# A change to a kernel

A Trainium2 kernel in raw Bass. Each change is traced through the code before it is run; then its result is given, and at the end why.

## The inputs

From the reference program:

~~~python
D_MODEL = 1024
BATCH = 1
SEQ = 256
DEPTH = 2
CTX_LEN = 256
GRID_W = 64
GLA_HEADS = 4
GLA_KEY = D_MODEL // 2
GLA_VAL = D_MODEL
GLA_DK = GLA_KEY // GLA_HEADS
GLA_DV = GLA_VAL // GLA_HEADS
GLA_GATE_RANK = 16
GLA_TAU = 16.0
GLA_CHUNK = 64
MLA_HEADS = D_MODEL // 128
MLA_Q_RANK = 3 * D_MODEL // 8
MLA_KV_RANK = D_MODEL // 4
MLA_NOPE = 128
MLA_ROPE = 64
MLA_V = 128
MLA_SCALE = (MLA_NOPE + MLA_ROPE) ** -0.5
ROPE_F = MLA_ROPE // 4
ROPE_BASE = 10000.0
Q_BLOCK = 128
CONV_CH = D_MODEL
CONV_WIDTH = 31
D_FF = 128 * ((8 * D_MODEL // 3 + 127) // 128)
FFN_CONV_WIDTH = 3
DN_ALPHA = (2.0 * DEPTH) ** 0.25
DN_BETA = (8.0 * DEPTH) ** -0.25
NORM_EPS = 1e-6
IN_SPLITS = (GLA_KEY, GLA_KEY, GLA_VAL, GLA_VAL, GLA_GATE_RANK, GLA_GATE_RANK,
             MLA_Q_RANK, MLA_KV_RANK, MLA_ROPE, 2 * CONV_CH, 3 * D_MODEL)
N_IN = sum(IN_SPLITS)
N_MIXERS = 4
HEAD_DIM = 64
N_HEADS = D_MODEL // HEAD_DIM
ROT_DIM = HEAD_DIM // 4
ROPE_THETA = 500000.0
N_HEADS_DIL = 8
def setup_inputs(seed=0):
    out = dict(first_inputs(seed))
    for name, value in second_inputs(seed + 1).items():
        if name != "x":
            out[name + "_2"] = value
    return out
def setup_inputs(seed=0):
    import zlib
    import numpy as np
    out = dict(_drawn_inputs(seed))
    spreads = {}
    factors = {'ctx': 7.696,
     'c_ctx': 4.781,
     'b_ada': 5.178,
     'b_in': 8.0,
     'gla_wa_f': 8.0,
     'gla_ba_f': 8.0,
     'gla_wa_b': 8.0,
     'gla_ba_b': 8.0,
     'gla_norm_g': 8.0,
     'mla_q_norm': 8.0,
     'mla_kv_norm': 8.0,
     'mla_wuq': 8.0,
     'mla_wukv': 3.214,
     'mla_wo': 2.933,
     'conv_db': 8.0,
     'conv_ln_g': 8.0,
     'conv_ln_b': 8.0,
     'ffn_db': 8.0,
     'g_ple_2': 7.563}
    for name, (base, spread) in spreads.items():
        noise = np.random.default_rng([zlib.crc32(name.encode()), seed]).standard_normal(out[name].shape)
        drawn = base * np.exp(spread * noise) if base else spread * noise
        out[name] = __import__('jax').numpy.asarray(drawn.astype(out[name].dtype))
    for name, factor in factors.items():
        out[name] = (out[name] * factor).astype(out[name].dtype)
    return out
~~~

## The kernel

This version passes the check below. Parts that the changes do not touch are left out, as marked.

~~~python
import math
from contextlib import ExitStack
import numpy as np
import concourse.bass as bass
from concourse import mybir
F32 = mybir.dt.float32
F32R = mybir.dt.float32r
U8 = mybir.dt.uint8
I32 = mybir.dt.int32
ALU = mybir.AluOpType
ACT = mybir.ActivationFunctionType
AX = mybir.AxisListType.X
P = 128
D = 1024
KD = D // P
SEQ = 256
# ... lines 17 to 107 left out
class Plan:
# ... lines 109 to 112 left out
        self.strand, self.pool, self.turn = "gemm", None, {}
        self.on("gemm", *range(BANKS))
        self.first, self.count, self.chunk0 = {}, {}, {}
        self.units, self.unit_at, self.split_after = [], {}, {}
        self.narrow, self.narrow_done, self.narrow_first, self.narrow_after = [], [], {}, {}
# ... lines 118 to 121 left out
        self.first[name], self.count[name] = len(self.tile_at), n
# ... lines 123 to 130 left out
    def tiles(self, name, n):
        self.reserve(name, n)
        for j in range(n):
            self.place(self.first[name] + j)
# ... lines 135 to 158 left out
        self.narrow_first[name] = len(self.narrow)
# ... lines 160 to 180 left out
    def last(self, name):
        return self.first[name] + self.count[name] - 1
def build(nc, a, consts, late_consts, masks, const_at, out):
# ... lines 184 to 206 left out
    X, AH, AL, WH, WL, b_at = area(
# ... lines 208 to 223 left out
    XT, _ = area(g_at, ("token_rows", [P, 4, D]))
# ... lines 225 to 268 left out
    QK, V2, C2, PTK, P2, CS, SN, _ = area(
# ... lines 270 to 273 left out
    PW, _ = area(b_at + KD * 1024, ("ple_add", [P, KD, SEQ]))
# ... lines 275 to 284 left out
    RS, RSP, EPSC = GR[:, 0:SEQ], GR[:, SEQ:512], RSC[:, 2:3]
# ... lines 286 to 289 left out
    def unit_slot(u):
        first, branch, mix_out, up, late = (pl.unit_at[pl.first[name]] for name in ("co0.0", "co0.1", "wout0", "up0", "co1.0"))
# ... lines 292 to 342 left out
    pl = Plan()
# ... lines 344 to 353 left out
        pl.gemm(name, [(cols_chunk(w, c0), ends) for c0 in c0s], lambda i: split)
# ... lines 355 to 411 left out
    def window_tiles(l):
        win = W["w_in"][l].rearrange("(t p) n -> p t n", p=P)
        for items in window[l]:
            for what, *of in items:
# ... lines 416 to 418 left out
                elif what == "a":
                    m = of[0]
# ... lines 421 to 493 left out
    for l in range(2):
# ... lines 495 to 519 left out
        else:
            wd = W["w_in_dil_2"][0]
            pl.on("gemm", 0, 1, 2, 3)
            pl.narrow_gemm("dqk", [(cols_chunk(wd, g * 1536 + c), (1, 1)) for g in range(3)
# ... lines 524 to 544 left out
        pl.tiles(f"mpost{l}", 1)
        pl.tiles(f"fpre{l}", 1)
        wo = W["w_ff_out_2"][l].rearrange("(t p) n -> p t n", p=P)
        for h in range(2):
            pl.on("gemm", 0, 1, 2, 3)
# ... lines 550 to 562 stand in the diff
    pl.tiles("xout", 4)
    pe_done = {"gemm": nc.alloc_semaphore("pe_done"), "side": nc.alloc_semaphore("side_done")}
    bank_free = [nc.alloc_semaphore(f"bank_free{b}") for b in range(BANKS)]
    ring_in = [nc.alloc_semaphore(f"ring_in{s}") for s in range(RING)]
    events = {}
    def ev(name):
        if name not in events:
            events[name] = nc.alloc_semaphore(name)
        return events[name]
    def done(t):
        strand, count = pl.tile_at[t]
        return pe_done[strand], count
    def made(t):
        return pe_done[pl.tile_at[t][0]], 1
    def freed(t):
        return bank_free[pl.tile_bank[t]], pl.tile_use[t]
    def free(t):
        return bank_free[pl.tile_bank[t]], 1
    def bank(t, n0=0, n1=512):
        return PS[:, pl.tile_bank[t], n0:n1]
# ... lines 583 to 609 left out
    F, N = pl.first, pl.count
# ... lines 611 to 623 left out
        tiles = [("co", q) for q in range(2, 16)] + [("mo", m) for m in range(KD)]
# ... lines 625 to 632 left out
    core = ExitStack()
    block = core.enter_context(nc.Block())
    @block.sync
    def _(sp):
        for i, c in enumerate((a["c"][0], a["c_ctx"])):
            sp.dma_start(CT[:, i, :], c.rearrange("(t p) -> p t", p=P), allow_slow_non_contiguous=True).then_inc(ev("c_in"), 16)
        def small_loads(n):
            if n == 0:
                sp.dma_start(CN[:, :], consts).then_inc(ev("consts_in"), 16)
                for t in range(2):
                    sp.dma_start(XT[:, t, :], a["x"][0, t * P:(t + 1) * P, :]).then_inc(ev("tokens_in"), 16)
                    sp.dma_start(XT[:, 2 + t, :], a["ctx"][0, t * P:(t + 1) * P, :]).then_inc(ev("tokens_in"), 16)
            if n == pl.chunk0["gr0"] + 1:
                sp.dma_start(TD.rearrange("p a n -> p (a n)")[:, 0:masks.shape[1]], masks).then_inc(ev("masks_in"), 16)
            for l in range(2):
                if n == pl.chunk0[f"gr{l}"]:
                    if l:
                        sp.wait_ge(*done(pl.last("down0")))
                    sp.dma_start(BV[:, :], a["b_in"][l, C_V:C_V + D].partition_broadcast(P))\
                        .then_inc(ev("v_bias_in"), 16)
            if n == pl.chunk0["sqk"] + RING:
                sp.wait_ge(*done(pl.last("ln2_1")))
                sp.dma_start(C2[:, :], late_consts).then_inc(ev("late_in"), 16)
                sp.dma_start(CS[:, :].bitcast(I32), a["positions_2"][0].partition_broadcast(P))\
                    .then_inc(ev("late_in"), 16)
            for l in range(2):
                if n == (pl.chunk0["sqk"] + RING if l == 0 else pl.chunk0["ffin1.0"]):
                    if l:
                        sp.wait_ge(*done(F["pt0"]))
                    for t in range(2):
                        sp.dma_start(P2[:, t, :], a["p_2"][l, 0, t * P:(t + 1) * P, :]).then_inc(ev("ple_in"), 16)
        for n, loads in enumerate(pl.loads):
            small_loads(n)
            if n >= RING:
                if n - RING in pl.split_after:
                    sp.wait_ge(ev("w_lo"), pl.split_after[n - RING])
                elif n - RING in pl.narrow_after:
                    for v in range(pl.narrow_after[n - RING] - 2, pl.narrow_after[n - RING]):
                        sp.wait_ge(*low_made(v))
                else:
                    sp.wait_ge(pe_done["gemm"], pl.chunk_at[n - RING])
            for spec, src in loads:
                sp.dma_start(part(n, spec), src).then_inc(ring_in[n % RING], 16)
        for t in range(2):
            for h in range(2):
                sp.wait_ge(*freed(F["xout"] + 2 * t + h))
            sp.dma_start(out[0, t * P:(t + 1) * P, :], XT[:, t, :]).then_inc(ev("stored"), 16)
        sp.wait_ge(ev("stored"), 32)
    def narrow_weights(v):
        c, j = pl.narrow[v]
        _, kt, n = pl.loads[c][0][0]
        w = part(c, (0, kt, n))
        if kt == KD:
            return c, w[:, :, j * P:(j + 1) * P], KD
        half = (kt + 1) // 2
# ... lines 688 to 697 left out
    def _(pool):
# ... lines 699 to 715 left out
        pool.dma_start(XD, X[:, :, :].rearrange("p k n -> p (k n)")).then_inc(ev("x_saved"), 16)
        pool.wait_ge(ev("x_saved"), 16)
        pool.wait_ge(*done(pl.last("mo0.6")))
        pool.dma_start(X[:, :, :].rearrange("p k n -> p (k n)"), XD).then_inc(ev("x_back"), 16)
        pool.wait_ge(*done(pl.last("down0")))
# ... lines 721 to 723 left out
    def _(pe):
# ... lines 725 to 729 left out
        def parts(t, n, ready, tokens=None):
# ... lines 731 to 734 left out
            for tok in range(tokens or 1):
                for k in range(KD):
                    if ready:
                        ready(k)
                    for w, x in ((wh, AH), (wh, AL), (wl, AH)):
                        first, last = k == 0 and w is wh and x is AH, k == KD - 1 and w is wl
                        if tokens:
                            mm = pe.matmul(bank(t, tok * P, tok * P + P), x[:, k, tok * P:(tok + 1) * P], w[:, k, :],
                                           start=first, stop=last)
                        else:
                            mm = pe.matmul(bank(t, 0, n), w[:, k, :], x[:, k, 0:n], start=first, stop=last)
# ... lines 746 to 760 left out
        def value_rows(l):
            for c in range(4):
# ... lines 763 to 766 left out
                for half in range(2):
                    start_tile(t + half)
                    for j in range(2):
                        tok = slice((2 * half + j) * P, (2 * half + j + 1) * P)
# ... lines 771 to 829 left out
        def cols(name, kt, opnd, n, ready=None, after=lambda i: None, skip=0):
            c, t, seen = pl.chunk0[name] + skip // 2, F[name] + skip, 0
            while t <= pl.last(name):
# ... lines 833 to 872 left out
        def squares(t):
            ready = counter("squares", KD)
            def add(m):
                if m < 0:
                    return
                if m == 0:
                    start_tile(t)
                ready(m)
                mm = pe.matmul(bank(t, 0, SEQ), cn("ones"), SQ2[:, m, :], start=m == 0, stop=m == KD - 1)
                if m == KD - 1:
                    mm.then_inc(*made(t))
            return add
# ... lines 885 to 933 left out
        def narrow_down(l, ready):
            for m in range(KD):
# ... lines 936 to 938 left out
                for j in range(4):
                    v = pl.narrow_first[f"down{l}"] + 4 * m + j
                    pe.wait_ge(*low_made(v))
                    for i in range(narrow_weights(v)[2]):
                        if m == 0:
                            ready(k)
                        first, last = k == 0, k == FT1 - 1
# ... lines 946 to 954 left out
        def narrow_deep(name, half, ready, add=None):
            for m in range(KD):
                t = F[f"{name}.{half}"] + m
                start_tile(t)
                out = bank(t, 0, SEQ)
                for j in range(2):
                    v = pl.narrow_first[f"{name}.{half}"] + 2 * m + j
                    pe.wait_ge(*low_made(v))
                    for k in range(KD):
                        if m == 0:
                            ready(KD * j + k)
                        mm = thrice(out, v, k, HN[:, KD * j + k, :], j + k == 0, j == 1 and k == KD - 1)
                    mm.then_inc(*made(t))
                if add:
                    add(m - 1)
            if add:
                add(KD - 1)
# ... lines 972 to 1011 left out
        def turn(t, pairs):
            start_tile(t)
            for i, src in enumerate(pairs):
                mm = pe.transpose(bank(t, i * P, i * P + P), src, cn("ident"))
            mm.then_inc(*made(t))
# ... lines 1017 to 1025 left out
        def counter(name, n):
            n0 = counters.get(name, 0)
            counters[name] = n0 + n
            return lambda k: pe.wait_ge(ev(name), n0 + k + 1)
# ... lines 1030 to 1168 left out
        for l in range(2):
# ... lines 1170 to 1314 left out
            narrow_down(l, counter("ffn_h", FT1))
            last_added(F[f"ln2_{l}"], n, SQG if l else SQA)
        for l in range(2):
            if l == 0:
                run(narrow_cols("sqk", a_ready(), squares(F["mpre0"]), 3))
# ... lines 1320 to 1325 left out
                def logits(p):
# ... lines 1327 to 1329 left out
                    for j in range(2):
                        r = slice(64 * j, 64 * j + 64)
# ... lines 1332 to 1336 left out
                for p in range(9):
                    if p < 8:
                        t = F[f"sc{p}"]
                        start_tile(t)
                        counter("failures", 1)(0)
# ... lines 1342 to 1349 left out
                    if p:
                        t = F[f"so{p - 1}"]
                        start_tile(t)
                        counter("stick_exp", 1)(0)
# ... lines 1354 to 1364 left out
                add = squares(F["mpost0"])
                cols("b2out0", KD, B2, SEQ, lambda k: pe.wait_ge(*freed(F[f"so{k}"])), lambda i: add(i - 1))
            else:
                def rotated(i):
                    t = F["drot"] + i
                    start_tile(t)
                    pe.wait_ge(*freed(F["dqk"] + i))
                    pe.matmul(bank(t, 0, SEQ), cn("rot_partial"), QK[:, i, :], start=True, stop=True).then_inc(*made(t))
                for i, _ in enumerate(narrow_cols("dqk", a_ready(), squares(F["mpre1"]), 4)):
# ... lines 1374 to 1382 left out
                def dscores(u):
                    h, qt = u // 2, u % 2
                    r = slice(64 * (h % 2), 64 * (h % 2) + 64)
# ... lines 1386 to 1407 left out
                for u in range(17):
                    if u < 16:
                        counter("probs", 1)(0)
                        for jt in range(u % 2 + 1):
                            turn(F[f"d.t{u}"] + jt,
# ... lines 1413 to 1418 left out
                    pe.wait_ge(*freed(F[f"d.v{u}"]))
                add = squares(F["mpost1"])
                cols("b2out1", 4, B2, SEQ, None, lambda i: add(i - 1))
            add(KD - 1)
# ... lines 1423 to 1431 stand in the diff
            w = part(c, (0, 2, D))
            for m in range(KD):
                start_tile(t)
                for k in range(2):
                    mm = pe.matmul(bank(t, 0, SEQ), w[:, k, m * P:(m + 1) * P], PTK[:, k, :], start=k == 0, stop=k == 1)
# ... lines 1437 to 1446 stand in the diff
    def gla_parts(c, s, c0):
        return c[:, :, c0:c0 + SEQ].rearrange("p h (n w) -> p h n w", w=2 * s)
    def e_parts(n, s):
        return level_e(n).rearrange("p h (n w) -> p h n w", w=2 * s)
    def halves(d, s):
        return (slice(s, 2 * s), slice(0, s)) if d == 0 else (slice(0, s), slice(s, 2 * s))
    a_stages = ["m0", "f0", "m1", "f1", "s0", "t0", "u0", "s1", "t1", "u1"]
    a_before = [None, "mo0.6", "up0", "mo1.6", "up1", "sv", "ffin0.1", "pg0", "dv", "ffin1.1"]
    @block.scalar
    def _(act):
        def op(dst, src, f, inc, **kw):
            act.activation(dst, src, f, **kw).then_inc(*inc)
# ... lines 1459 to 1473 left out
        def split(u):
# ... lines 1475 to 1480 left out
            op(unit_parts(u)[0], w, ACT.Copy, (ev("w_hi"), 1))
# ... lines 1482 to 1488 left out
        def narrow(u, more=3):
            while n_narrow[0] <= u + more and narrow_near(n_narrow[0], u):
                v = n_narrow[0]
                n_narrow[0] += 1
                c, w, kn = narrow_weights(v)
                act.wait_ge(ring_in[c % RING], ring_count[c])
                if v >= 4:
                    act.wait_ge(pe_done["gemm"], pl.narrow_done[v - 4])
                op(NH[:, v % 4, 0:kn, :], w, ACT.Copy, (ev("narrow_hi"), 1))
        def square(m):
            op(SQ2[:, m, :], X[:, m, 0:SEQ], ACT.Square, (ev("squares"), 1))
        def high(g, m):
            op(AN[:, m, 0:SEQ], X[:, m, 0:SEQ], ACT.Copy, (ev("n_hi"), 1), scale=vec(g, m))
        def operand2(k, g, t, x_made, first):
            act.wait_ge(*done(pl.last(a_before[k])))
            for m in range(KD):
# ... lines 1505 to 1510 stand in the diff
            act.wait_ge(*done(t))
            own(x, bank(t, 0, SEQ), ACT.Ln, scale=1.0 / D, bias=EPSC)
            op(x, x, ACT.Exp, free(t), scale=-0.5)
        def ahead(t):
# ... lines 1515 to 1517 left out
        def modulated(dst, m, n_segs):
            for s in range(n_segs):
                i = slice(s * SEQ, (s + 1) * SEQ)
                ins = act.activation(dst[:, i], X[:, m, i], ACT.Identity, scale=GS[:, m, s:s + 1],
                                     bias=BS[:, m, s:s + 1])
            return ins
        def operand(k, l, what, n_segs):
            def one(m):
                if m == 0:
                    act.wait_ge(*done(pl.last(a_before[k])))
                modulated(AF[:, m, :], m, n_segs).then_inc(ev("operand_a"), 1)
            return one
        def operand_split(l):
            hi = AN[:, :, 0:SEQ] if l else AH
            def one(m):
                if m == 0:
                    act.wait_ge(*done(pl.last(a_before[2 * l + 1])))
# ... lines 1535 to 1538 left out
                op(hi[:, m, :], TD[:, m % 2, 0:toks(l)], ACT.Copy, (ev("a_hi"), 1))
# ... lines 1540 to 1548 left out
        def residual(name, l, what, n, sq, old, meanwhile={}):
            def square(m):
                act.wait_ge(ev("resid_sum"), x_sum[0] + m + 1)
                if m == 0 and old is not None:
                    act.wait_ge(*done(old))
                op(sq[:, m, 0:n], X[:, m, 0:n], ACT.Square, (ev("resid_sq"), 1))
            for m in range(KD):
# ... lines 1556 to 1561 left out
                for s in segs(l):
                    i = slice(s * SEQ, (s + 1) * SEQ)
                    ins = act.activation(TA[:, m % 2, i], bank(t, s * SEQ, (s + 1) * SEQ), ACT.Copy,
                                         scale=mod(l, what, m, s))
                ins.then_inc(*free(t))
                if m:
                    square(m - 1)
            square(KD - 1)
# ... lines 1570 to 1579 left out
        def rescale(l, g, b, m, n):
            op(X[:, m, 0:n], X[:, m, 0:n], ACT.Identity, (ev("x_ready"), 1), scale=vec(f"{g}{l}", m),
               bias=vec(f"{b}{l}", m))
        def scaled(l, g, b, n, then):
            root(TD[:, 3, 0:n])
            for m in range(KD):
                act.wait_ge(ev("normed"), normed[0] + 1)
                op(X[:, m, 0:n], X[:, m, 0:n], ACT.Identity, (ev("x_ready"), 1), scale=vec(f"{g}{l}", m),
# ... lines 1588 to 1602 left out
        def ada_rows(l, b):
# ... lines 1604 to 1609 left out
            for j in range(4):
                r = slice(32 * j, 32 * j + 2)
                ins = act.activation(AR[r, b % 4, :], bank(t, 0, P)[r, :], ACT.Copy)
# ... lines 1613 to 1630 left out
        def gla_item(l, what, of):
            if what == "ada":
                ada_slot()
            elif what == "g":
                m, t = of[0], F[f"conv{l}.{of[0]}"] + 1
# ... lines 1636 to 1643 left out
        def gla(l):
            n_steps = 16 * len(sets[l])
            def rectangles(l, c0, i):
                s, d = STEPS[i]
                for b in range(2):
# ... lines 1649 to 1653 left out
                    for g in range(0, P, 2 * s):
                        queries, keys = (slice(g + h.start, g + h.stop) for h in halves(d, s))
                        ins = act.activation(AT[keys, b, :, b * P + queries.start:b * P + queries.stop],
                                             src[keys, :, queries], ACT.Copy)
# ... lines 1658 to 1665 left out
            for n_step in range(n_steps):
# ... lines 1667 to 1684 left out
                if i == 15 and c0 == 0:
                    for d, cum in enumerate((CF, CB)):
                        act.wait_ge(*done(pl.last(f"ga{l}.{c0}.{12 + d}")))
# ... lines 1688 to 1704 left out
        for l in range(2):
            n = toks(l)
            if l == 0:
                act.wait_ge(*done(pl.last("vec")))
            else:
                act.wait_ge(*done(pl.last("down0")))
            act.wait_ge(ev("gate_w_in"), 96 * (l + 1))
            if l:
                act.wait_ge(*done(pl.last("ln2_0")))
            else:
                act.wait_ge(*done(pl.last("xin")))
# ... lines 1716 to 1753 left out
            act.wait_ge(*freed(pl.last(f"v{l}")))
# ... lines 1755 to 1786 left out
            def latent(m):
# ... lines 1788 to 1791 left out
                if m == 0:
                    act.wait_ge(*done(pl.last(f"gs{l}.0")))
# ... lines 1794 to 1853 left out
            def filler(name, q):
                if name == "mo":
                    if q == 0:
                        act.wait_ge(*done(pl.last(f"co{l}.7")))
# ... lines 1858 to 1863 left out
            def mla_high(h):
                for v in (u for u in range(n_units) if mla_unit(u)[0] == h):
                    act.wait_ge(*freed(F[f"m{l}.v{v}"]))
                op(mla_halves(l, h)[0], (B if l else QN)[:, h, 0:n], ACT.Copy, (ev("mla_hi"), 1))
            exps(0)
            exps(1)
            for u in range(0, n_units, 2):
                nk = 512 - sets[l][u // 16]
                for j in range(2):
# ... lines 1873 to 1876 left out
                    op(PT[:, j, 0:nk], bank(t, 0, nk), ACT.Copy, free(t))
# ... lines 1878 to 1889 left out
            for m in range(KD):
# ... lines 1891 to 1894 left out
                op(out_halves(l, m)[0], G[:, m, 0:n], ACT.Copy, (ev("out_hi"), 1))
            assert l or ada_seen[0] == 3 * len(ada_late)
            up, up1 = pl.unit_at.get(F[f"up{l}"]), pl.narrow_first["up1"]
# ... lines 1898 to 1902 left out
            residual(f"wout{l}", l, 2, n, SQB, pl.last(f"mo{l}.7"),
# ... lines 1904 to 1923 left out
            def hidden_high(m):
                act.wait_ge(ev("ffn_full"), FT1 * l + m + 1)
                op(H2N[:, m, 0:n], TD[:, 2 * (m % 2) + 1, 0:n], ACT.Copy, (ev("ffn_hi"), 1))
            for i in range(2 * FT1):
# ... lines 1928 to 1937 left out
                op(UP[:, 2 * half + m % 2, 0:len(segs(l)), 1:1 + SEQ],
                   bank(t, 0, n).rearrange("p (s n) -> p s n", n=SEQ), ACT.Copy, free(t))
# ... lines 1940 to 1954 left out
            if l == 0:
                down = pl.narrow_first["down0"]
# ... lines 1957 to 1963 left out
                residual(f"down{l}", l, 5, n, SQA, pl.last("up0"), {m: (lambda m=m: wide_weights(m)) for m in range(KD)})
# ... lines 1965 to 1968 left out
        resid2 = [0]
        act.wait_ge(ev("eps_set"), 1)
        def rows_scaled(name):
            for i in range(N[name]):
                t = F[name] + i
                narrow(pl.narrow_first[name] + 2 * i + 1, 2)
                act.wait_ge(*done(t))
                for k in range(2):
                    ins = act.activation(V2[:, k, i * 256:(i + 1) * 256], bank(t, k * 256, k * 256 + 256), ACT.Copy,
                                         scale=RSC[:, k:k + 1])
                ins.then_inc(*free(t))
        for l in range(2):
            def updated(m):
                act.wait_ge(ev("resid2"), resid2[0] + m + 1)
            if l == 0:
                down, queries = pl.narrow_first["down1"], pl.narrow_first["sqk"]
# ... lines 1985 to 1990 left out
                residual("down1", 1, 5, SEQ, SQG, pl.last("wout1"),
                         {m: (lambda m=m: down_weights(m)) for m in range(KD)})
                narrow(queries + 3, 0)
                def trunk(m):
                    if m == 0:
                        act.wait_ge(*done(pl.last(a_before[4])))
                        act.wait_ge(*freed(pl.last("ln2_1")))
                    high("mpre0", m)
                    square(m)
                scaled(1, "l2g", "l2b", SEQ, trunk)
                deviation2(RS, F["mpre0"])
                for i in range(16):
                    narrow(pl.narrow_first["sqk"] + i, 4 if i < 2 else 3)
                t = F["rc0"]
                act.wait_ge(*done(t))
                op(RSC[:, 0:2], bank(t, 0, 2), ACT.Copy, free(t))
# ... lines 2007 to 2017 left out
                for p in range(8):
                    if p + 1 < 8:
                        softplus(p + 1)
                    act.wait_ge(ev("stick_arg"), p + 1)
# ... lines 2022 to 2033 stand in the diff
                act.wait_ge(*freed(t))
                rows_scaled("dv")
                def dexp(u):
                    nk = 384 * (u % 2 + 1)
# ... lines 2038 to 2043 left out
                for u in range(16):
                    if u < 15:
                        dexp(u + 1)
                    for jt in range(u % 2 + 1):
                        t = F[f"d.t{u}"] + jt
                        act.wait_ge(*done(t))
# ... lines 2050 to 2056 stand in the diff
                    narrow(pl.narrow_first[f"ffin{l}.0"] + ahead2[m], 0)
                if m == KD - 1:
                    log_table()
                act.wait_ge(*done(t))
                if m == 0:
                    act.wait_ge(*freed(F[f"mpre{l}"]))
                    act.wait_ge(ev("resid2"), resid2[0])
# ... lines 2064 to 2069 stand in the diff
                for m in range(16):
                    narrow(pl.narrow_first[f"ffin{l}.{h}"] + m, 4)
                    act.wait_ge(*freed(F[f"ffin{l}.{h}"] + m))
                    if m == 0 and h:
                        act.wait_ge(pe_done["gemm"], pl.narrow_done[pl.narrow_first[f"ffout{l}.0"] + 15])
                    op(HN[:, m, 0:SEQ], TD[:, 2 + m % 2, 0:SEQ], ACT.Square, (ev("ff_hi"), 1))
                    op(TD[:, 2 + m % 2, 0:SEQ], TD[:, 2 + m % 2, 0:SEQ], ACT.Square, (ev("ff_full"), 1))
                def both(m):
                    t = F[f"ffout{l}.{h}"] + m
                    if h:
                        act.wait_ge(*freed(t))
                        op(SQ2[:, m, :], Y[:, m, :], ACT.Square, (ev("squares"), 1))
                    else:
                        act.wait_ge(*done(t))
                        if m == 0:
                            act.wait_ge(*done(F[f"fpre{l}"]))
                            act.wait_ge(ev("resid2"), resid2[0])
# ... lines 2087 to 2105 stand in the diff
                if m < KD - 1:
                    narrow(pl.narrow_first[f"pg{l}"] + m, 4)
                act.wait_ge(*freed(t))
                if m >= 2:
                    act.wait_ge(ev("resid2"), resid2[0] + m - 1)
                op(TA[:, 2 + m % 2, 0:SEQ], TA[:, m % 2, 0:SEQ], ACT.Sigmoid, (ev("ple_sig"), 1))
                if m >= 2 and l == 0:
                    if m == 2:
                        act.wait_ge(*freed(F["ple0"]))
                    square(m - 2)
            if l == 0:
                updated(6)
                square(6)
                act.wait_ge(*done(pl.last(a_before[7])))
                for m in range(KD - 1):
                    high("mpre1", m)
                log_table()
                updated(KD - 1)
                high("mpre1", KD - 1)
                square(KD - 1)
            resid2[0] += KD
# ... lines 2127 to 2133 stand in the diff
        def own(ins):
            n_own[0] += 1
            ins.then_inc(ev("dve_chain"), 1)
            dve.wait_ge(ev("dve_chain"), n_own[0])
        tt, stt, ts = dve.tensor_tensor, dve.scalar_tensor_tensor, dve.tensor_scalar
        def operand_a():
            for m in range(KD):
                dve.wait_ge(*freed(F["xin"] + m))
                for s in range(2):
                    i = slice(s * SEQ, (s + 1) * SEQ)
                    ins = ts(AF[:, m, i], X[:, m, i], mod(0, 1, m, s), mod(0, 0, m, s), ALU.mult, ALU.add)
# ... lines 2145 to 2170 left out
        def merge(name, n, first, kept=False):
            for m in range(KD):
# ... lines 2173 to 2175 left out
                dst = G if first else TD
                d = m if first else 0
# ... lines 2178 to 2180 left out
                if not first:
# ... lines 2182 to 2186 left out
        def narrow(u, more=3):
            while n_narrow[0] <= u + more and narrow_near(n_narrow[0], u):
                v = n_narrow[0]
                n_narrow[0] += 1
                _, w, kn = narrow_weights(v)
                dve.wait_ge(ev("narrow_hi"), v + 1)
                tt(NL[:, v % 4, 0:kn, :], w, NH[:, v % 4, 0:kn, :].bitcast(F32), ALU.subtract).then_inc(ev("narrow_lo"), 1)
# ... lines 2194 to 2210 left out
        def residual(name, n, sq, meanwhile=lambda m: None):
            def squares(m):
                r_sq[0] += 1
                if m:
                    dve.wait_ge(ev("resid_sq"), r_sq[0])
                    ins = tt(TD[:, 1, 0:n], sq[:, 0, 0:n] if m == 1 else TD[:, 1, 0:n], sq[:, m, 0:n], ALU.add)
                    if m < KD - 2:
                        own(ins)
                    else:
                        ins.then_inc(ev("ln_sum"), 1)
            if r_sum[0]:
                dve.wait_ge(ev("x_ready"), r_sum[0])
            for m in range(KD):
# ... lines 2224 to 2227 left out
                stt(X[:, m, 0:n], X[:, m, 0:n], ALPHA, TA[:, m % 2, 0:n], ALU.mult, ALU.add)\
                    .then_inc(ev("resid_sum"), 1)
                dve.wait_ge(ev("resid_sum"), r_sum[0])
                if 0 < m < KD - 1:
                    ins = tt(TD[:, 0, 0:n], X[:, 0, 0:n] if m == 1 else TD[:, 0, 0:n], X[:, m, 0:n], ALU.add)
# ... lines 2233 to 2236 left out
                if m:
                    squares(m - 1)
# ... lines 2239 to 2247 left out
        def layer_norm(t, n, then=lambda m: None):
            def centred(m):
                own(tt(X[:, m, 0:n], X[:, m, 0:n], TD[:, 2, 0:n], ALU.subtract))
# ... lines 2251 to 2254 left out
            for m in range(KD):
                if m >= 2:
                    centred(m)
                tt(X[:, m, 0:n], X[:, m, 0:n], TD[:, 3, 0:n], ALU.mult).then_inc(ev("normed"), 1)
# ... lines 2259 to 2275 left out
        for i in range(KD):
            t = F["xin"] + i
            dve.wait_ge(*done(t))
            dve.tensor_copy(X[:, i, :], bank(t)).then_inc(*free(t))
# ... lines 2280 to 2306 left out
        for l in range(2):
# ... lines 2308 to 2389 left out
            if l:
                dve.wait_ge(*done(pl.last("up0")))
# ... lines 2392 to 2432 left out
            def diff(n_step):
                c0, (s, d) = sets[l][n_step // 16], STEPS[n_step % 16]
                if n_step >= 4:
                    dve.wait_ge(*done(pl.last(f"ga{l}.{sets[l][(n_step - 4) // 16]}.{(n_step - 4) % 16}")))
# ... lines 2437 to 2640 left out
            up1 = pl.narrow_first["up1"]
# ... lines 2642 to 2700 left out
            else:
                down, up_last = pl.narrow_first["down0"], pl.unit_at[pl.last("up0")]
# ... lines 2703 to 2725 left out
            def down_weights(m):
                for j in range(4):
                    narrow(pl.narrow_first[f"down{l}"] + 4 * m + j, 4 if 4 * m + j < 28 else 0)
                if l and m == KD - 1:
                    narrow(pl.narrow_first["sqk"] + 2, 0)
# ... lines 2731 to 2734 left out
        resid2 = [0]
        n_operand = [0]
        def operand2(g, m):
            n_operand[0] += 1
            dve.wait_ge(ev("n_hi"), n_operand[0])
            stt(AN[:, m, SEQ:512], X[:, m, 0:SEQ], vec(g, m), AN[:, m, 0:SEQ].bitcast(F32), ALU.mult,
# ... lines 2741 to 2747 stand in the diff
                    dve.wait_ge(*freed(F[name] + m))
                    own(stt(TD[:, m % 2, 0:SEQ], Y[:, m, :], vec(g, m), RSP, ALU.mult, ALU.mult))
# ... lines 2750 to 2757 stand in the diff
                    operand2("mpre0", m)
                    if m == KD - 2:
                        narrow(pl.narrow_first["sqk"] + 3, 0)
                layer_norm(F["ln2_1"], SEQ, trunk)
            else:
                for m in range(KD):
                    operand2("mpre1", m)
            if l == 0:
                def queries(i):
                    t = F["sqk"] + i
                    narrow(pl.narrow_first["sqk"] + i, 4 if i < 2 else 3)
# ... lines 2769 to 2771 left out
                    tt(QK[:, i, :], bank(t, 0, SEQ), RS, ALU.mult).then_inc(*free(t))
# ... lines 2773 to 2795 left out
                for i in range(N["sv"]):
                    narrow(pl.narrow_first["sv"] + 2 * i + 1, 2)
# ... lines 2798 to 2811 left out
                def outputs(p):
                    t = F[f"so{p}"]
                    dve.wait_ge(*done(t))
                    if p == 0:
                        dve.wait_ge(*done(pl.last("wout1")))
# ... lines 2817 to 2825 left out
            else:
                def rotated(i):
                    rotate(F["drot"] + i, QK[:, i, :], CS[:, :], SN[:, :], "rope_d", i % 2)
                for i in range(24):
                    narrow(pl.narrow_first["dqk"] + i, 4 if i < 2 else 3)
                    if i == 0:
                        scale(F["mpre1"])
                        dve.wait_ge(ev("tables"), 2)
                        tt(SN[:, :], SN[:, :], RS, ALU.mult)
                        own(tt(CS[:, :], CS[:, :], RS, ALU.mult))
# ... lines 2836 to 2839 left out
                for i in range(N["dv"]):
                    narrow(pl.narrow_first["dv"] + 2 * i + 1, 2)
                def dmax(u):
# ... lines 2843 to 2846 left out
                    for jt in range(qt + 1):
                        t = F[f"d.s{u}"] + jt
                        c = slice(jt * 384, jt * 384 + 384)
# ... lines 2850 to 2856 left out
                def dvalue(u):
                    h, qt = u // 2, u % 2
                    t = F[f"d.v{u}"]
                    r = slice(64 * (h % 2), 64 * (h % 2) + 64)
# ... lines 2861 to 2864 left out
                for u in range(16):
# ... lines 2866 to 2869 left out
                       ALU.mult).then_inc(ev("probs"), 1)
                    if u + 2 < 16:
                        dmax(u + 2)
                    if u >= 2:
# ... lines 2874 to 2881 stand in the diff
                    dve.wait_ge(ev("ff_full"), FT2 * l + 16 * h + m + 1)
                    tt(HN[:, m, SEQ:512], TD[:, 2 + m % 2, 0:SEQ], HN[:, m, 0:SEQ].bitcast(F32),
                       ALU.subtract).then_inc(ev("ff_h"), 1)
                for m in range(16):
                    t = F[f"ffin{l}.{h}"] + m
                    x = TD[:, 2 + m % 2, 0:SEQ]
                    narrow(pl.narrow_first[f"ffin{l}.{h}"] + m, 3 if m else 4)
# ... lines 2889 to 2891 left out
                    if m >= 2:
                        dve.wait_ge(ev("ff_h"), FT2 * l + 16 * h + m - 1)
                    if m == 0 and h == 0:
                        scale(F[f"fpre{l}"])
                    stt(x, bank(t, 0, SEQ), 0.0, RS, ALU.max, ALU.mult).then_inc(*free(t))
                low_half(15)
                def both(m):
                    t = F[f"ffout{l}.1"] + m
                    dve.wait_ge(*done(t))
                    dve.wait_ge(*freed(F[f"ffout{l}.0"] + m))
                    tt(Y[:, m, :], bank(t, 0, SEQ), Y[:, m, :], ALU.add).then_inc(*free(t))
                for i in range(16):
                    narrow(pl.narrow_first[f"ffout{l}.{h}"] + i)
                    if h and i >= 2 and i % 2 == 0:
# ... lines 2906 to 2913 stand in the diff
                own(tt(TD[:, m % 2, 0:SEQ], PW[:, m, :], TA[:, 2 + m % 2, 0:SEQ], ALU.mult))
                resid2[0] += 1
                tt(X[:, m, 0:SEQ], X[:, m, 0:SEQ], TD[:, m % 2, 0:SEQ], ALU.add).then_inc(ev("resid2"), 1)
                dve.wait_ge(ev("resid2"), resid2[0])
            for m in range(KD):
                t = F[f"pg{l}"] + m
                if m == 0:
                    narrow(pl.narrow_first[f"pg{l}"], 4)
                dve.wait_ge(*done(t))
                if m == 0:
                    scale(F[f"ple{l}"])
                tt(TA[:, m % 2, 0:SEQ], bank(t, 0, SEQ), RS, ALU.mult).then_inc(*free(t))
                if m:
                    add_row(m - 1)
                    if m < KD - 1:
                        narrow(pl.narrow_first[f"pg{l}"] + m, 4)
# ... lines 2930 to 2954 left out
~~~

## The check

Each version is built for the chip and then run in the instruction-level simulator with its race detector on. The run must end, and the outputs must be finite and agree with the reference within bounds. A version can fail by a data race, a semaphore race, a deadlock, NaN or inf, wrong values, a read of memory that it has not written, or a refusal by the build. The simulator fills memory that was never written with NaN and refuses most reads of bytes that still belong to an earlier tile.

## Change 1, to the kernel above

~~~diff
--- before.py
+++ after.py
@@ -550,13 +550,14 @@
             pl.narrow_gemm(f"ffin{l}.{h}", [(cols_chunk(W["w_ff_in_2"][l], c), (1, 1))
                                             for c in range(h * 2048, h * 2048 + 2048, 256)], "cols")
             pl.on("gemm", 4, 5, 6)
+            if h:
+                pl.tiles(f"pt{l}", 1)
             pl.narrow_gemm(f"ffout{l}.{h}", [([((0, 16, P), wo[:, 16 * h:16 * h + 16, m * P:(m + 1) * P])],
                                               (0, 1)) for m in range(KD)], "cols")
         pl.on("side", 7)
         pl.tiles(f"fpost{l}", 1)
         pl.tiles(f"ple{l}", 1)
         pl.on("gemm", *range(7))
-        pl.tiles(f"pt{l}", 1)
         wp = W["w_ple_2"][l].rearrange("(t p) n -> p t n", p=P)
         pl.gemm(f"pw{l}", [([((0, 2, D), wp)], 8)])
         pl.narrow_gemm(f"pg{l}", [(cols_chunk(W["w_ple_gate_2"][l], c), (1, 1)) for c in range(0, D, 256)], "cols")
@@ -1423,9 +1424,9 @@
             run(narrow_cols(f"ffin{l}.0", a_ready(), squares(F[f"fpre{l}"]), 2))
             narrow_deep(f"ffout{l}", 0, counter("ff_h", 16))
             run(narrow_cols(f"ffin{l}.1"))
-            narrow_deep(f"ffout{l}", 1, counter("ff_h", 16), squares(F[f"fpost{l}"]))
             pe.wait_ge(ev("ple_in"), 32 * (l + 1))
             turn(F[f"pt{l}"], [P2[:, tok, j * P:(j + 1) * P] for j in range(2) for tok in range(2)])
+            narrow_deep(f"ffout{l}", 1, counter("ff_h", 16), squares(F[f"fpost{l}"]))
             c, t = pl.chunk0[f"pw{l}"], F[f"pw{l}"]
             arrived(c)
             pe.wait_ge(*freed(F[f"pt{l}"]))
@@ -1437,10 +1438,10 @@
                 mm.then_inc(*made(t))
                 t += 1
             run(narrow_cols(f"pg{l}", a_ready(), squares(F[f"ple{l}"])))
-        pe.wait_ge(ev("resid2"), 2 * 3 * KD)
-        for t in range(2):
-            for h in range(2):
-                turn(F["xout"] + 2 * t + h, [X[:, 4 * h + m, t * P:(t + 1) * P] for m in range(4)])
+        for h in range(2):
+            pe.wait_ge(ev("resid2"), 2 * 3 * KD - 4 * (1 - h))
+            for t in range(2):
+                turn(F["xout"] + 2 * h + t, [X[:, 4 * h + m, t * P:(t + 1) * P] for m in range(4)])
     def mod(l, what, m, s):
         i = 8 * what + m
         return MOD[:, l, i, s:s + 1]
@@ -1505,6 +1506,8 @@
                 x_made(m)
                 high(g, m)
                 square(m)
+                if m == 1:
+                    narrow(first, 3)
             narrow(first, 4)
             deviation2(RS, t)
         def deviation2(x, t):
@@ -2022,12 +2025,16 @@
                     x = XS[:, p % 2, :, :]
                     op(x, x, ACT.Exp, (ev("stick_exp"), 1))
             else:
-                deviation2(RS, F["mpre1"])
                 for i in range(24):
                     t = F["dqk"] + i
-                    narrow(pl.narrow_first["dqk"] + i, 4 if i < 2 else 3)
+                    if i >= 2:
+                        narrow(pl.narrow_first["dqk"] + i)
                     act.wait_ge(*done(t))
                     op(QK[:, i, :], bank(t, 0, SEQ), ACT.Copy, free(t))
+                    if i < 2:
+                        narrow(pl.narrow_first["dqk"] + i, 4)
+                    if i == 1:
+                        deviation2(RS, F["mpre1"])
                 t = F["rc1"]
                 act.wait_ge(*done(t))
                 op(RSC[:, 0:2], bank(t, 0, 2), ACT.Copy, free(t))
@@ -2050,7 +2057,7 @@
                         if u >= 2:
                             act.wait_ge(*done(F[f"d.v{u - 2}"]))
                         op(PDT[:, u % 2, jt * 384:(jt + 1) * 384], bank(t, 0, 384), ACT.Copy, free(t))
-            ahead2 = {5: 0, 6: 1, 7: 3}
+            ahead2 = {5: 0, 6: 1}
             for m in range(KD):
                 t = F[f"b2out{l}"] + m
                 if m in ahead2:
@@ -2064,6 +2071,7 @@
                 op(SQ2[:, m, :], bank(t, 0, SEQ), ACT.Square, (ev("squares"), 1))
                 op(Y[:, m, :], bank(t, 0, SEQ), ACT.Copy, free(t))
             deviation2(RSP, F[f"mpost{l}"])
+            narrow(pl.narrow_first[f"ffin{l}.0"], 2)
             operand2(5 + 3 * l, f"fpre{l}", F[f"fpre{l}"], updated, pl.narrow_first[f"ffin{l}.0"])
             resid2[0] += KD
             for h in range(2):
@@ -2087,19 +2095,31 @@
                         op(Y[:, m, :], bank(t, 0, SEQ), ACT.Copy, free(t))
                 for i in range(16):
                     narrow(pl.narrow_first[f"ffout{l}.{h}"] + i)
+                    if h and i == 2:
+                        t = F[f"pt{l}"]
+                        act.wait_ge(*done(t))
+                        op(PTK[:, :, :], bank(t).rearrange("p (k n) -> p k n", k=2), ACT.Copy, free(t))
                     if i >= 2 and i % 2 == 0:
                         both(i // 2 - 1)
                 both(KD - 1)
             deviation2(RSP, F[f"fpost{l}"])
-            narrow(pl.narrow_first[f"pg{l}"], 3)
-            t = F[f"pt{l}"]
-            act.wait_ge(*done(t))
-            op(PTK[:, :, :], bank(t).rearrange("p (k n) -> p k n", k=2), ACT.Copy, free(t))
+            narrow(pl.narrow_first[f"pg{l}"], 2)
+            def ple_rows(*of):
+                for m in of:
+                    t = F[f"pw{l}"] + m
+                    act.wait_ge(*done(t))
+                    op(PW[:, m, :], bank(t, 0, SEQ), ACT.Copy, free(t))
+            ple_rows(0, 1)
+            act.wait_ge(*done(pl.last(a_before[6 + 3 * l])))
             for m in range(KD):
-                t = F[f"pw{l}"] + m
-                act.wait_ge(*done(t))
-                op(PW[:, m, :], bank(t, 0, SEQ), ACT.Copy, free(t))
-            operand2(6 + 3 * l, f"ple{l}", F[f"ple{l}"], updated, pl.narrow_first[f"pg{l}"])
+                updated(m)
+                high(f"ple{l}", m)
+                square(m)
+                ple_rows(*((2, 3), (4,), (5,), (6,), (7,), (), (), ())[m])
+                if m == 1:
+                    narrow(pl.narrow_first[f"pg{l}"], 3)
+            narrow(pl.narrow_first[f"pg{l}"], 4)
+            deviation2(RS, F[f"ple{l}"])
             resid2[0] += KD
             for m in range(KD):
                 t = F[f"pg{l}"] + m
@@ -2127,7 +2147,7 @@
         for i in range(4):
             t = F["xout"] + i
             act.wait_ge(*done(t))
-            op(XT[:, i // 2, i % 2 * 512:i % 2 * 512 + 512], bank(t), ACT.Copy, free(t))
+            op(XT[:, i % 2, i // 2 * 512:i // 2 * 512 + 512], bank(t), ACT.Copy, free(t))
     @block.vector
     def _(dve):
         n_own = [0]
@@ -2741,7 +2761,8 @@
                 ALU.subtract).then_inc(ev("operand_a"), 1)
         def scale(t):
             dve.wait_ge(*freed(t))
-        def post(t, name, g, g2):
+        def post(t, name, g, g2, first):
+            narrow(first, 1)
             dve.wait_ge(*freed(t))
             for m in range(KD + 1):
                 if m < KD:
@@ -2750,8 +2771,12 @@
                     resid2[0] += 1
                     tt(X[:, m, 0:SEQ], X[:, m, 0:SEQ], TD[:, m % 2, 0:SEQ], ALU.add).then_inc(ev("resid2"), 1)
                     dve.wait_ge(ev("resid2"), resid2[0])
+                if m == 0:
+                    narrow(first, 2)
                 if m:
                     operand2(g2, m - 1)
+                if m == 4:
+                    narrow(first, 3)
         for l in range(2):
             if l == 0:
                 def trunk(m):
@@ -2874,8 +2899,7 @@
                         dvalue(u - 2)
                 dvalue(14)
                 dvalue(15)
-            narrow(pl.narrow_first[f"ffin{l}.0"] + 3, 0)
-            post(F[f"mpost{l}"], f"b2out{l}", f"mpost{l}", f"fpre{l}")
+            post(F[f"mpost{l}"], f"b2out{l}", f"mpost{l}", f"fpre{l}", pl.narrow_first[f"ffin{l}.0"])
             for h in range(2):
                 def low_half(m):
                     dve.wait_ge(ev("ff_hi"), FT2 * l + 16 * h + m + 1)
@@ -2906,8 +2930,7 @@
                         both(i // 2 - 1)
                 if h:
                     both(KD - 1)
-            narrow(pl.narrow_first[f"pg{l}"], 3)
-            post(F[f"fpost{l}"], f"ffout{l}.1", f"fpost{l}", f"ple{l}")
+            post(F[f"fpost{l}"], f"ffout{l}.1", f"fpost{l}", f"ple{l}", pl.narrow_first[f"pg{l}"])
             def add_row(m):
                 dve.wait_ge(*freed(F[f"pw{l}"] + m))
                 dve.wait_ge(ev("ple_sig"), KD * l + m + 1)
~~~

### Trace

1. The diff, hunk by hunk.
- Plan: tile `pt{l}` moves from banks 0-6, after ffout, to banks 4, 5, 6, ahead of `ffout{l}.1`.
- PE: the `turn` of pt moves ahead of `narrow_deep(..., 1, ...)`.
- PE, xout: the h loop becomes outer, tile index `2 * h + t`, `resid2` waited at 44 and then 48.
- ACT `operand2`: extra `narrow(first, 3)` at m == 1.
- ACT dqk: `deviation2(RS, mpre1)` moves after i == 1; narrows 0 and 1 move after the copies.
- ACT: `ahead2` loses entry 7, and `narrow(ffin, 2)` is added.
- ACT: the PTK copy moves into the ffout.1 loop at i == 2; PW copies are interleaved with high/square through `ple_rows`.
- ACT xout: destination becomes `XT[:, i % 2, i // 2 * 512...]`.
- DVE: `post` takes `first` and narrows in stages; the two narrows before it go.

2. Plan against PE for pt. The plan places ffin.1, pt, ffout.1, pw, pg. PE issues ffin.1, `turn(pt)`, ffout.1, pw, pg. The counts in `pe_done["gemm"]` therefore agree. P2: PE still waits `ple_in` at 32·(l+1) before the turn. For l = 1 the reload waits `done(F["pt0"])`, which now simply comes earlier.

3. Can pt's bank stall ffout.1? Three banks hold pt and two ffout tiles, so ffout m = 2 waits for pt to be freed. At i = 2 ACT runs `narrow(first+2)`, reaching v = 5, whose slot waits `narrow_done` of v = 1, the last of tile m = 0. That tile follows pt on PE and does not need pt's bank. ACT then waits done(pt), copies and frees. Tile 2 uses v = 4 and 5, already split into highs. No cycle. For l = 1, PTK is overwritten after done(pt1), and the skill's TensorE page says that matmuls complete in program order, so pw0's reads are over. PE's `freed(pt)` still covers the pw reads.

4. The ple section. ACT does `narrow(pg, 2)`: v = pg+2 waits ffout.1's v = 14, done with tile 7. `ple_rows(0, 1)` waits pw0 and pw1; PE needs only PTK and the chunk for them. pw7 reuses pw0's bank out of seven, which ACT has freed. DVE: `narrow(pg, 1)`, freed(fpost), the m = 0 addition, `narrow(pg, 2)`; the highs for v = 0..2 precede ACT's m loop. DVE at m = 1 waits `n_hi` from ACT's `high(0)`, which needs only resid2 of m = 0. DVE at m = 4 needs the high of pg+3, made by ACT at its m == 1. ACT's `narrow(pg, 4)` waits pg tile 0, which needs operand_a 8; DVE gives that once `high(7)` is made. No wait points back. `add_row` waits `freed(pw+m)`; `ple_rows(0, 1)` and the groups (2,3),(4),(5),(6),(7) cover every row. AN is protected by the kept `done(pl.last(a_before[6 + 3 * l]))`, SQ2 by done(fpost) inside the preceding deviation2.

5. The mpost to fpre section. ACT narrows ffin+0 and +1 at m = 5 and 6, then +2 before operand2, +3 at m == 1 and +4 at the end. DVE narrows up to 1, 2 (after m = 0's addition) and 3 (after m = 4). Each high precedes the point where DVE asks for it. Closed.

6. The dqk section. Does ACT's wait on dqk0 precede a high that dqk0 needs? The last narrow in the pg0 loops is `pg+6` with 4 more, which is pg+10; with eight pg tiles that is dqk+2. So highs and lows 0..2 are the most made earlier, subject to `narrow_near`. The old ACT order waited for mpre1 before making dqk+3, so PE's squares did not need it. The body of `narrow_cols` is left out, so whether dqk0 can finish without v = 3 is not shown in print; if all four leading tiles were interleaved over k with the squares, the old order would already have stuck at mpre1. After dqk0, ACT makes 3 and 4 (the latter waiting dqk0), and DVE follows with the lows. `freed(dqk0)` is given before ACT waits for dqk1, so `rotated(0)` cannot hold it.

7. xout on PE. resid2 rises by 8 three times per layer, 48 in all. The value 44 means that m = 0..3 of the last addition have finished. For h = 0 PE reads X chunks 0..3; for h = 1 chunks 4..7 at 48. Both reads are covered.

8. xout on ACT. Tile i = 2h + t gives t = i % 2 and h = i // 2. Tiles write: i = 0 XT[:, 0, 0:512]; i = 1 XT[:, 1, 0:512]; i = 2 XT[:, 0, 512:1024]; i = 3 XT[:, 1, 512:1024]. The numbering agrees between PE and ACT.

9. Who reads XT? SP, whose lines are not in the diff:
`for h in range(2): sp.wait_ge(*freed(F["xout"] + 2 * t + h))` then `sp.dma_start(out[0, t * P:(t + 1) * P, :], XT[:, t, :])`.
For t = 0 it waits on tiles 0 and 1, then reads XT[:, 0, 0:1024]. Bytes 2048..4095 of that row are written by tile 2. Is tile 2 ordered by some other wait? `freed` names one bank's semaphore at one use. The four xout tiles follow pg under `pl.on("gemm", *range(7))`; no printed `pl.on` between them narrows the set, so seven banks in rotation give tiles 0, 1 and 2 different banks. Even on a shared bank, tile 1's count would come before tile 2's. ACT issues tile 2's copy after tile 1's, and PE's h = 1 turn first waits for resid2 at 48, four DVE additions later. So SP can start the first store while tile 2 is not even transposed. Nothing orders ACT's write at i = 2 with this DMA read.

10. The second store waits for tiles 2 and 3, and tile 1 precedes them on ACT. Its halves are tiles 1 and 3; tile 3 is waited for, and tile 1 was waited for in the t = 0 round. That store is sound. Only output rows 0..127, columns 512..1023, are exposed.

11. A second place: the writes of XT at i = 0 and 1 can now start at resid2 = 46, which ACT waits for at m = 7 of its pg loop, while DVE may still work on m = 6 and 7 with PW, TA and TD. XT lies at `g_at`; the area lines are left out, so an overlap cannot be settled. It would be the same class of fault.

12. Weighing. The pt, ple, ffin and dqk reorderings show no cycle. The xout renumbering was carried to PE and ACT but not to SP's waits, so on every schedule the first store lacks an order against tile 2's copy. XT[:, 0, 512:] would hold old bytes, so the values would also be wrong, but the race detector meets the unordered pair first. The forecast is a data race on XT.

Verdict before the run: it fails with a data race (chance of passing: 3 in 100).

### Result

The version failed with a data race.

~~~text
RaceCondition: Single-core race (core 0)
WRITE(token_rows_77) without proper synchronization with prior op READ(token_rows_77) that updates stored to 16, but this WRITE only waited on stored >= 0. The prior op is SDMA packets on HWDGE queue of SP (qSPDynamicHW) engines 0,1,2,3,4,5,6,7,8,9,10,11,12,13,14,15 (#416 on engine 0).
Prior Instruction I-1083 :  SP DMACopy wait:S[bank_free6]>=148 out=[dt.float32@out_0_dram_set:[[1024, 128], [1, 1024]]] in=[dt.float32@token_rows_77_set:[[4096, 128], [1, 1024]]] queue=qSPDynamicHW mode=Copy oob_is_err=True cce_op=AluOpType.bypass single_packet=False ant_dge_precooked=True  update:S[stored]+=16
Current Instruction I-22923 : ACT Activation wait:S[pe_done]>=856 out=[dt.float32@token_rows_77_set+512:[[4096, 128], [1, 512]]] in=[dt.float32@banks_set:[[4096, 128], [1, 512]], 0, 1, 0] func=ActivationFunctionType.Copy  update:S[bank_free0]++1
~~~

## Trying a fix

Step 9 found this: the read of `token_rows_77` that waits `bank_free6` at 148 is SP's first store, and the ACT write at `+512`, freeing `bank_free0`, is tile 2's copy. SP must follow the new numbering `2 * h + t`, so that store t waits for both of its halves.

~~~diff
--- before.py
+++ after.py
@@ -677,5 +677,5 @@
         for t in range(2):
             for h in range(2):
-                sp.wait_ge(*freed(F["xout"] + 2 * t + h))
+                sp.wait_ge(*freed(F["xout"] + 2 * h + t))
             sp.dma_start(out[0, t * P:(t + 1) * P, :], XT[:, t, :]).then_inc(ev("stored"), 16)
         sp.wait_ge(ev("stored"), 32)
~~~

The first store now waits for tiles 0 and 2, the second for tiles 1 and 3, which are the writers of their rows. Both waits name increments that ACT gives without needing SP, so no cycle arises. The run had already reached tile 2's copy, after all additions, so an overlap of XT with earlier work would likely have shown. What remains is a wrong value or a fault in the last two copies; a pass is very likely. Chance of passing: 95 in 100.

The patched version passed the check.

The patched version passed, so waiting `2 * h + t` gives each store both halves of its rows; it was not run on a chip. The patch cures the fault and takes back no part of the change. Each store reads both halves of its rows, so each still needs an `h = 1` tile and cannot start on a left half alone. The pass covers the reordered hunks together, none of them alone.

## Why change 1 failed

The rule that decides the case is that a store must be ordered after the completion of every copy whose result it is to read, and it comes from the message together with the code's semaphores. Before the change, tiles `2 * t` and `2 * t + 1` were the two halves of row block t, so SP's two waits covered exactly what its store read.

A chip would be harmed: the Trainium skill's overview says that engines run in parallel and synchronize only through semaphores, so output rows 0 to 127 could be stored with a stale right half (not run).

The trace in hindsight. The forecast was right. Step 9 decided it, by setting SP's unchanged waits beside the new tile order; step 8 supplied the map, and both hold. Step 10 holds too: the second store's halves are tiles 1 and 3, both waited for. Step 6 rests on the left-out body of `narrow_cols`, and step 11 on left-out area lines. The patched version keeps both places unchanged and passed, so neither the feared dqk stall nor an XT overlap was a failure in the simulator.

To carry over. When tiles are renumbered, check every place that indexes them: producer, copier, and the engine that waits on their semaphores before a store, comparing the bytes each wait covers with the bytes the store reads.
